# Hand the low-half split of one early MoE weight unit from the vector queue to the GpSimd queue, and tidy two constant lists

A Trainium2 kernel in raw Bass, reviewed for correctness before it was run.

## The reference

~~~python
import math
import jax, jax.numpy as jnp
from jax import lax
import numpy as np
D_MODEL = 1024
BATCH = 1
SEQ = 256
DEPTH = 2
HEAD_DIM = 64
BLOCK = 128
ROPE_THETA = 10000.0
EPS = 1e-6
NEG = -1e30
N_BRANCH = 3
BRANCH_WIDTH = D_MODEL // 4
SB_HEADS = BRANCH_WIDTH // HEAD_DIM
MLA_HEADS = 4
MLA_V = BRANCH_WIDTH // MLA_HEADS
MLA_NOPE = 64
MLA_ROPE = 32
MLA_Q_LORA = D_MODEL // 4
MLA_KV_LORA = D_MODEL // 8
DIL_CONFIGS = ((128, 1), (512, 4), (2048, 16))
DIL_HEADS = BRANCH_WIDTH // HEAD_DIM
SB_COLS = 3 * SB_HEADS * HEAD_DIM
MLA_COLS = MLA_Q_LORA + MLA_KV_LORA + MLA_ROPE
DIL_COLS = len(DIL_CONFIGS) * 3 * DIL_HEADS * HEAD_DIM
GATE_COLS = N_BRANCH * D_MODEL
IN_COLS = SB_COLS + MLA_COLS + DIL_COLS + GATE_COLS
N_GROUPS = 4
EXPERTS_PER_GROUP = 4
N_EXPERTS = N_GROUPS * EXPERTS_PER_GROUP
TOP_K = 2
D_EXPERT = D_MODEL // 4
kernel_name = "hybrid_sb_mla_dilated_hmoe"
def rmsnorm(x, g):
    xf = x.astype(jnp.float32)
    y = xf * lax.rsqrt(jnp.mean(xf * xf, axis=-1, keepdims=True) + EPS)
    return (y * g.astype(jnp.float32)).astype(x.dtype)
def apply_rope(x, pos):
    dim = x.shape[-1]
    inv_freq = ROPE_THETA ** (-jnp.arange(0, dim, 2, dtype=jnp.float32) / dim)
    ang = pos.astype(jnp.float32)[:, :, None, None] * inv_freq
    cos, sin = jnp.cos(ang), jnp.sin(ang)
    x1, x2 = jnp.split(x.astype(jnp.float32), 2, axis=-1)
    return jnp.concatenate([x1 * cos - x2 * sin, x1 * sin + x2 * cos], axis=-1).astype(x.dtype)
def query_blocks(t):
    b, s, h, d = t.shape
    return t.reshape(b, s // BLOCK, BLOCK, h, d).transpose(1, 0, 2, 3, 4)
def merge_blocks(t):
    nb, b, q, h, d = t.shape
    return t.transpose(1, 0, 2, 3, 4).reshape(b, nb * q, h, d)
def stick_breaking_attention(q, k, v):
    b, s, h, dh = q.shape
    scale = dh ** -0.5
    key_pos = jnp.arange(s)
    starts = jnp.arange(s // BLOCK) * BLOCK
    def one_block(args):
        q_blk, start = args
        z = jnp.einsum('bqhd,bkhd->bhqk', q_blk, k, preferred_element_type=jnp.float32) * scale
        qpos = start + jnp.arange(BLOCK)
        strict = key_pos[None, :] < qpos[:, None]
        log_beta = jax.nn.log_sigmoid(z)
        log_one_minus = jnp.where(strict, jax.nn.log_sigmoid(-z), 0.0)
        after = lax.cumsum(log_one_minus, axis=3, reverse=True) - log_one_minus
        w = jnp.where(strict, jnp.exp(log_beta + after), 0.0)
        return jnp.einsum('bhqk,bkhd->bqhd', w.astype(v.dtype), v)
    return merge_blocks(lax.map(one_block, (query_blocks(q), starts)))
def mla_attention(c_q, c_kv, k_rope_raw, pos, g_q_lat, w_uq, g_kv_lat, w_ukv):
    b, s, _ = c_q.shape
    q = (rmsnorm(c_q, g_q_lat) @ w_uq).reshape(b, s, MLA_HEADS, MLA_NOPE + MLA_ROPE)
    q_nope = q[..., :MLA_NOPE]
    q_rope = apply_rope(q[..., MLA_NOPE:], pos)
    kv = (rmsnorm(c_kv, g_kv_lat) @ w_ukv).reshape(b, s, MLA_HEADS, MLA_NOPE + MLA_V)
    k_nope, v = kv[..., :MLA_NOPE], kv[..., MLA_NOPE:]
    k_rope = apply_rope(k_rope_raw[:, :, None, :], pos)[:, :, 0]
    scale = (MLA_NOPE + MLA_ROPE) ** -0.5
    key_pos = jnp.arange(s)
    starts = jnp.arange(s // BLOCK) * BLOCK
    def one_block(args):
        qn, qr, start = args
        sc = (jnp.einsum('bqhd,bkhd->bhqk', qn, k_nope, preferred_element_type=jnp.float32)
              + jnp.einsum('bqhd,bkd->bhqk', qr, k_rope, preferred_element_type=jnp.float32)) * scale
        qpos = start + jnp.arange(BLOCK)
        causal = key_pos[None, :] <= qpos[:, None]
        p = jax.nn.softmax(jnp.where(causal, sc, NEG), axis=-1)
        return jnp.einsum('bhqk,bkhd->bqhd', p.astype(v.dtype), v)
    return merge_blocks(lax.map(one_block, (query_blocks(q_nope), query_blocks(q_rope), starts)))
def dilated_group_attention(q, k, v, window, dilation):
    b, s, h, dh = q.shape
    L = window // dilation
    s_pad = -(-s // window) * window
    n = s_pad // dilation
    nb = n // L
    def strided_blocks(t):
        t = jnp.pad(t, ((0, 0), (0, s_pad - s), (0, 0), (0, 0)))
        t = t.reshape(b, n, dilation, h, dh).transpose(0, 2, 1, 3, 4)
        return t.reshape(b, dilation, nb, L, h, dh)
    qb, kb, vb = strided_blocks(q), strided_blocks(k), strided_blocks(v)
    prev = lambda t: jnp.pad(t, ((0, 0), (0, 0), (1, 0), (0, 0), (0, 0), (0, 0)))[:, :, :-1]
    kw = jnp.concatenate([prev(kb), kb], axis=3)
    vw = jnp.concatenate([prev(vb), vb], axis=3)
    sc = jnp.einsum('brnqhd,brnkhd->brnhqk', qb, kw, preferred_element_type=jnp.float32) * (dh ** -0.5)
    a = jnp.arange(L)[:, None]
    c = jnp.arange(2 * L)[None, :]
    band = (c >= a) & (c <= a + L)
    has_prev = jnp.arange(nb) > 0
    valid = band[None] & ((c >= L)[None] | has_prev[:, None, None])
    sc = jnp.where(valid[None, None, :, None], sc, NEG)
    lse = jax.nn.logsumexp(sc, axis=-1)
    p = jnp.exp(sc - lse[..., None])
    o = jnp.einsum('brnhqk,brnkhd->brnqhd', p.astype(v.dtype), vw)
    o = o.reshape(b, dilation, n, h, dh).transpose(0, 2, 1, 3, 4).reshape(b, s_pad, h, dh)[:, :s]
    lse = lse.transpose(0, 1, 2, 4, 3).reshape(b, dilation, n, h).transpose(0, 2, 1, 3).reshape(b, s_pad, h)[:, :s]
    return o, lse
def hybrid_mixer(h, pos, w_in, g_q_lat, w_uq, g_kv_lat, w_ukv, w_branch, w_out):
    b, s, _ = h.shape
    proj = h @ w_in
    sb, mla, dil, gate_logits = jnp.split(
        proj, [SB_COLS, SB_COLS + MLA_COLS, SB_COLS + MLA_COLS + DIL_COLS], axis=-1)
    sb = sb.reshape(b, s, 3, SB_HEADS, HEAD_DIM)
    o_a = stick_breaking_attention(sb[:, :, 0], sb[:, :, 1], sb[:, :, 2])
    c_q, c_kv, k_rope_raw = jnp.split(mla, [MLA_Q_LORA, MLA_Q_LORA + MLA_KV_LORA], axis=-1)
    o_b = mla_attention(c_q, c_kv, k_rope_raw, pos, g_q_lat, w_uq, g_kv_lat, w_ukv)
    dil = dil.reshape(b, s, len(DIL_CONFIGS), 3, DIL_HEADS, HEAD_DIM)
    outs, lses = [], []
    for gi, (window, dilation) in enumerate(DIL_CONFIGS):
        qg = apply_rope(dil[:, :, gi, 0], pos)
        kg = apply_rope(dil[:, :, gi, 1], pos)
        o_g, lse_g = dilated_group_attention(qg, kg, dil[:, :, gi, 2], window, dilation)
        outs.append(o_g)
        lses.append(lse_g)
    alpha = jax.nn.softmax(jnp.stack(lses, axis=0), axis=0)
    o_c = jnp.sum(alpha[..., None] * jnp.stack(outs, axis=0).astype(jnp.float32), axis=0).astype(h.dtype)
    branches = jnp.stack([o_a.reshape(b, s, BRANCH_WIDTH),
                          o_b.reshape(b, s, BRANCH_WIDTH),
                          o_c.reshape(b, s, BRANCH_WIDTH)], axis=2)
    branch_d = jnp.einsum('bsnc,ncd->bsnd', branches, w_branch)
    gates = jax.nn.sigmoid(gate_logits.reshape(b, s, N_BRANCH, D_MODEL).astype(jnp.float32)).astype(h.dtype)
    merged = jnp.sum(gates * branch_d, axis=2)
    return merged @ w_out
def hierarchical_moe(h, w_group_router, b_group_router, w_expert_router, b_expert_router,
                     w_gate, w_up, w_down):
    b, s, d = h.shape
    t = h.reshape(b * s, d)
    group_logits = (t @ w_group_router).astype(jnp.float32) + b_group_router.astype(jnp.float32)
    group_prob = jax.nn.softmax(group_logits, axis=-1)
    g_top = jnp.argmax(group_logits, axis=-1)
    p_group = jnp.take_along_axis(group_prob, g_top[:, None], axis=-1)
    expert_logits = ((t @ w_expert_router).astype(jnp.float32)
                     + b_expert_router.astype(jnp.float32)).reshape(-1, N_GROUPS, EXPERTS_PER_GROUP)
    in_group = jnp.take_along_axis(expert_logits, g_top[:, None, None], axis=1)[:, 0]
    top_logit, top_i = lax.top_k(in_group, TOP_K)
    top_p = jax.nn.softmax(top_logit, axis=-1)
    expert_ids = g_top[:, None] * EXPERTS_PER_GROUP + top_i
    weights = p_group * top_p
    combine = jnp.sum(jax.nn.one_hot(expert_ids, N_EXPERTS, dtype=jnp.float32) * weights[..., None], axis=1)
    hid = jax.nn.silu(jnp.einsum('td,edf->tef', t, w_gate)) * jnp.einsum('td,edf->tef', t, w_up)
    out = jnp.einsum('tef,efd->td', hid * combine[:, :, None].astype(hid.dtype), w_down)
    return out.reshape(b, s, d)
def setup_inputs(seed: int = 0) -> dict:
    key = jax.random.key(seed)
    ks = jax.random.split(key, 24)
    f32 = jnp.float32
    def nrm(k, shape, fan_in):
        return jax.random.normal(k, shape, f32) * (fan_in ** -0.5)
    def gain(k, shape):
        return 1.0 + 0.02 * jax.random.normal(k, shape, f32)
    x = jax.random.normal(ks[0], (BATCH, SEQ, D_MODEL), f32)
    offset = jax.random.randint(ks[1], (BATCH, 1), 0, 4096, dtype=jnp.int32)
    positions = offset + jnp.arange(SEQ, dtype=jnp.int32)[None, :]
    return {
        "x": x,
        "positions": positions,
        "g_mix": gain(ks[2], (DEPTH, D_MODEL)),
        "w_in": nrm(ks[3], (DEPTH, D_MODEL, IN_COLS), D_MODEL),
        "g_q_lat": gain(ks[4], (DEPTH, MLA_Q_LORA)),
        "w_uq": nrm(ks[5], (DEPTH, MLA_Q_LORA, MLA_HEADS * (MLA_NOPE + MLA_ROPE)), MLA_Q_LORA),
        "g_kv_lat": gain(ks[6], (DEPTH, MLA_KV_LORA)),
        "w_ukv": nrm(ks[7], (DEPTH, MLA_KV_LORA, MLA_HEADS * (MLA_NOPE + MLA_V)), MLA_KV_LORA),
        "w_branch": nrm(ks[8], (DEPTH, N_BRANCH, BRANCH_WIDTH, D_MODEL), BRANCH_WIDTH),
        "w_out": nrm(ks[9], (DEPTH, D_MODEL, D_MODEL), D_MODEL),
        "g_ffn": gain(ks[10], (DEPTH, D_MODEL)),
        "w_group_router": nrm(ks[11], (DEPTH, D_MODEL, N_GROUPS), D_MODEL),
        "b_group_router": 0.01 * jax.random.normal(ks[12], (DEPTH, N_GROUPS), f32),
        "w_expert_router": nrm(ks[13], (DEPTH, D_MODEL, N_EXPERTS), D_MODEL),
        "b_expert_router": 0.01 * jax.random.normal(ks[14], (DEPTH, N_EXPERTS), f32),
        "w_gate": nrm(ks[15], (DEPTH, N_EXPERTS, D_MODEL, D_EXPERT), D_MODEL),
        "w_up": nrm(ks[16], (DEPTH, N_EXPERTS, D_MODEL, D_EXPERT), D_MODEL),
        "w_down": nrm(ks[17], (DEPTH, N_EXPERTS, D_EXPERT, D_MODEL), D_EXPERT),
        "g_final": gain(ks[18], (D_MODEL,)),
    }
def reference(x, positions, g_mix, w_in, g_q_lat, w_uq, g_kv_lat, w_ukv, w_branch, w_out, g_ffn,
              w_group_router, b_group_router, w_expert_router, b_expert_router,
              w_gate, w_up, w_down, g_final):
    for l in range(DEPTH):
        h = rmsnorm(x, g_mix[l])
        x = x + hybrid_mixer(h, positions, w_in[l], g_q_lat[l], w_uq[l], g_kv_lat[l], w_ukv[l],
                             w_branch[l], w_out[l])
        h = rmsnorm(x, g_ffn[l])
        x = x + hierarchical_moe(h, w_group_router[l], b_group_router[l], w_expert_router[l],
                                 b_expert_router[l], w_gate[l], w_up[l], w_down[l])
    return rmsnorm(x, g_final)
_drawn_inputs = setup_inputs
def setup_inputs(seed=0):
    import zlib
    import numpy as np
    out = dict(_drawn_inputs(seed))
    spreads = {}
    factors = {'g_q_lat': 8.0,
     'g_kv_lat': 6.711,
     'b_group_router': 3.814,
     'b_expert_router': 4.615,
     'g_final': 2.904}
    for name, (base, spread) in spreads.items():
        noise = np.random.default_rng([zlib.crc32(name.encode()), seed]).standard_normal(out[name].shape)
        drawn = base * np.exp(spread * noise) if base else spread * noise
        out[name] = __import__('jax').numpy.asarray(drawn.astype(out[name].dtype))
    for name, factor in factors.items():
        out[name] = (out[name] * factor).astype(out[name].dtype)
    return out
~~~

## The kernel before

This version passed the check below.

Parts that the change does not touch are left out, as marked.

~~~python
import numpy as np
D_MODEL = 1024
SEQ = 256
DEPTH = 2
HEAD = 64
THETA = 10000.0
EPS = 1e-6
NEG = -1e30
P = 128
TILES = SEQ // P
CHUNKS = D_MODEL // P
BRANCHES = 3
WIDTH = D_MODEL // 4
HEADS = WIDTH // HEAD
NOPE, ROPE = 64, 32
MLA_QK = NOPE + ROPE
GROUPS, PER_GROUP = 4, 4
EXPERTS = GROUPS * PER_GROUP
DIL = ((128, 1), (512, 4), (2048, 16))
UNIT = CHUNKS * WIDTH
RAW_SLOTS = 4
SPLIT_SLOTS = 3
MIX = ["sbq", "sbk", "cq", "ckv", "sbv", "kr", "d0q", "d0k", "d0v", "uq", "d1q", "ukv",
       "d1k", "d1v", "d2q", "d2k", "d2v"]
MIX += [f"gate{i}" for i in range(6)] + ["branch0"] + [f"gate{i}" for i in range(6, 12)]
MIX += ["branch1", "branch2"] + [f"out{i}" for i in range(4)]
FILL = {"ckv": CHUNKS * 128, "kr": CHUNKS * MLA_QK, "uq": 2 * HEADS * MLA_QK, "ukv": 512}
MIX_UNITS = len(MIX)
MOE = ["A0", "B0", "A1", "B1", "D0", "A2", "B2", "D1", "A3", "B3", "D2", "D3"]
DOWN_LOW = {"pool": [(0, 0), (0, 1), (2, 0)], "dve": [(1, 0), (1, 1), (2, 1)]}
MOE_SPLIT = [name for name in MOE if name[0] != "D"]
GROUP_UNITS = len(MOE_SPLIT)
MOE_UNITS = GROUPS * GROUP_UNITS
MOE_SLOTS = SPLIT_SLOTS + 1
DOWN_SLOTS = PER_GROUP
assert MIX_UNITS % RAW_SLOTS == MIX_UNITS % SPLIT_SLOTS == 0
assert GROUP_UNITS % RAW_SLOTS == GROUP_UNITS % MOE_SLOTS == 0
PJ = [(f"norm{c}", "dve") for c in range(4)]
PJ += [(n, "act") for n in ("sbq", "sbk", "cq", "ckv", "sbv", "kr", "d0q")]
PJ += [(n, "act") for n in ("d0k", "d0v", "uq0", "uq1", "d1q", "ukv0", "ukv1", "ukvv", "d1k", "d1v", "d2q",
                            "d2k", "d2v")]
PJ += [(f"gate{i}", "act") for i in range(6)] + [(f"branch0_{j}", "dve") for j in range(4)]
PJ += [(f"gate{i}", "act") for i in range(6, 12)]
PJ += [(f"branch{n}_{j}", "dve") for n in (1, 2) for j in range(4)]
PJ += [(f"moe_norm{c}", "dve") for c in range(4)] + [("logits", "dve"), ("rank", "dve")]
PJ_INDEX = {name: i for i, (name, _) in enumerate(PJ)}
PJ_BANKS = 3
PJ_TOTAL = {who: sum(w == who for _, w in PJ) for who in ("act", "dve")}
LAST_FILL = [{"uq": "uq1", "ukv": "ukvv"}.get(name, f"{name}_3" if name[:6] == "branch" else name)
             for name in MIX[:-4]]
ROTATIONS = ["kr", "d0q", "d0k", "uq0", "uq1", "d1q", "d1k", "d2q", "d2k"]
ROPE_PLACES = 3
SWAP_BLOCKS = {name: [(64, 80, 16), (80, 64, 16)] if name in ("kr", "uq0", "uq1") else
               [(row, row ^ 32, 32) for row in range(0, P, 32)] for name in ROTATIONS}
JOBS = [("mla", h, None) for h in range(HEADS)] + [("dil", h, b) for h in range(HEADS) for b in range(2)]
CONST = {}
_at = 0
for _name, _n in (("ident", 128), ("ones", 128), ("minus_half", 4), ("freq64", 1), ("freq96", 1), ("signed64", 1),
                  ("signed96", 1), ("before", 128),
                  ("later", 128), ("iota", 128),
                  ("sb_mask", 256), ("mla_mask", 384), ("dil_mask0", 384), ("dil_mask1", 768),
                  ("first4", 4), ("first16", 16)):
    CONST[_name] = (_at, _at + _n)
    _at += _n
CONST_COLS = _at
FRONT_COLS = CONST["before"][0]
PARAM = {"g_mix": (0, 8), "g_ffn": (8, 16), "g_q": (16, 18), "g_kv": (18, 19), "router": (19, 179),
         "bias": (179, 199)}
PARAM_COLS = 199
DVE_LAYER_STEPS = 55
ACT_LAYER_STEPS = 2
def build(nc, x, positions, mix_weights, moe_weights, params, g_final, constants, out):
    import concourse.bass as bass
    from concourse import mybir
    from contextlib import ExitStack
    F32, F32R, I32 = mybir.dt.float32, mybir.dt.float32r, mybir.dt.int32
    ALU, ACT, AX = mybir.AluOpType, mybir.ActivationFunctionType, mybir.AxisListType
    cursor = [(nc.sbuf_base + 63) // 64 * 64]
    def place(name, shape, dtype=F32, at=None):
        size = 4 * int(np.prod(shape[1:]))
        if at is None:
            at = cursor[0]
            cursor[0] += (size + 31) // 32 * 32
        return nc.alloc_sbuf_tensor_at(name, shape, dtype, offset=at), at
    raw, _ = place("raw", [P, RAW_SLOTS, UNIT])
    w_hi, _ = place("w_hi", [P, SPLIT_SLOTS, UNIT], F32R)
    w_lo, _ = place("w_lo", [P, SPLIT_SLOTS, UNIT], F32R)
    xt, _ = place("xt", [P, TILES, D_MODEL])
    hn, hn_at = place("hn", [P, TILES, D_MODEL])
    o_hi, o_lo = [None] * 3, [None] * 3
    for n in (1, 2):
        o_hi[n], _ = place(f"o_hi{n}", [P, 2, SEQ], F32R, hn_at + (n - 1) * 4096)
        o_lo[n], _ = place(f"o_lo{n}", [P, 2, SEQ], F32R, hn_at + (n - 1) * 4096 + 2048)
    hTf, hTf_at = place("hTf", [P, CHUNKS, SEQ])
    lat, _ = place("lat", [P, 3, SEQ], F32, hTf_at)
    lat_sq, _ = place("lat_sq", [P, 3, SEQ], F32, hTf_at + 3072)
    lat_diag, _ = place("lat_diag", [P, 4, P], F32, hTf_at + 6144)
    xgf, _ = place("xgf", [P, CHUNKS, P], F32, hTf_at)
    norm_diag, _ = place("norm_diag", [P, TILES, P], F32, hTf_at + 6144)
    merged, _ = place("merged", [P, CHUNKS, SEQ], F32, hTf_at)
    hT_hi, hh_at = place("hT_hi", [P, CHUNKS, SEQ], F32R)
    hT_lo, hl_at = place("hT_lo", [P, CHUNKS, SEQ], F32R)
    m_hi, _ = place("m_hi", [P, CHUNKS, SEQ], F32R, hh_at)
    m_lo, _ = place("m_lo", [P, CHUNKS, SEQ], F32R, hl_at)
    xg_hi, _ = place("xg_hi", [P, CHUNKS, P], F32R, hh_at)
# ... lines 106 to 132 left out
    o_lo[0], _ = place("o_lo0", [P, 2, SEQ], F32R)
    sbq, sbq_at = place("sbq", [P, 2, SEQ])
    sbk, _ = place("sbk", [P, 2, SEQ])
    sbv, _ = place("sbv", [P, TILES, WIDTH])
    probs, _ = place("probs", [P, 2, 768], F32, sbq_at)
    pT, pT_at = place("pT", [P, 6, P])
    kr, _ = place("kr", [P, SEQ], F32, pT_at)
    swapped = [place(f"swapped{i}", [P, 2, SEQ], F32, at)[0]
               for i, at in enumerate((pT_at + 1024, hTf_at + 3072, hTf_at + 6144))]
# ... lines 142 to 178 left out
    def exact(name):
        return exact_cst[:, ("ident", "before", "ones").index(name), :]
    def param(name):
        a, b = PARAM[name]
        return par[:, a:b]
    ctx = ExitStack()
    with ctx:
        ps = ctx.enter_context(nc.psum_tensor("ps", [P, 8, 512], F32))
        def sem(name):
            return ctx.enter_context(nc.semaphore(name))
        OV = ps[:, 3, :]
        SC = ps[:, 4:6, :].rearrange("p b n -> p (b n)")
        TR = ps[:, 6:8, :].rearrange("p b n -> p (b n)")
        GU = [ps[:, 0, :], ps[:, 1, :]]
        HT = [ps[:, 2, 0:256], ps[:, 3, 0:256]]
        SELT, SCOMB = ps[:, 2, 256:512], ps[:, 3, 256:256 + PER_GROUP]
        TR2 = ps[:, 6:8, 0:256]
        def alone(eng, sem_, value):
            eng.wait_ge(sem_, value)
            eng.sem_inc(waits_carried, 1)
# ... lines 199 to 256 left out
        def pj_emptied(name):
            i = PJ_INDEX[name]
            who = PJ[i][1]
            return who, sum(w == who for _, w in PJ[:i + 1])
        def moe_slot(v):
            slot = v % MOE_SLOTS
            return (extra_hi[:, :], extra_lo[:, :]) if slot == SPLIT_SLOTS else (w_hi[:, slot, :], w_lo[:, slot, :])
# ... lines 264 to 272 left out
        def _(sp):
            def load(n, slot, src, width):
                sp.wait_ge(split_lo, n + 1)
                sp.dma_start(raw[:, slot, 0:width], src).then_inc(weights_landed[slot], 16)
            def load_down(e, src, q=None):
                if q is None:
# ... lines 279 to 322 left out
        def _(act):
            def split(u, width=UNIT, hi=None):
                slot = u % RAW_SLOTS
                hi = w_hi[:, u % SPLIT_SLOTS, :] if hi is None else hi
                act.wait_ge(weights_landed[slot], 16 * (landed + u // RAW_SLOTS + 1))
                act.activation(hi[:, 0:width], raw[:, slot, 0:width], ACT.Copy).then_inc(split_hi, 1)
            act.dma_start(cst[:, 0:FRONT_COLS], constants[:, 0:FRONT_COLS]).then_inc(front_landed, 16)
            act.dma_start(pos_i[:, :], positions.broadcast_to([P, SEQ])).then_inc(pos_landed, 16)
# ... lines 331 to 347 left out
            with act.Fori(0, DEPTH) as layer:
# ... lines 349 to 351 left out
                def full(name):
                    act.wait_ge(pj_full, layer * len(PJ) + PJ_INDEX[name] + 1)
                def after(u):
                    if u < MIX_UNITS - 4:
                        full(LAST_FILL[u])
                    elif u < MIX_UNITS - 1:
                        act.wait_ge(out_used, layer * 3 + u - (MIX_UNITS - 4) + 1)
                    else:
                        act.wait_ge(mix_full, layer + 1)
# ... lines 361 to 397 left out
                after(3)
                act.activation(lat_sq[:, 2, :], pj("ckv")[:, 0:SEQ], ACT.Square).then_inc(lat_sq_ready, 1)
                copy("ckv", lat[:, 2, :], pj("ckv")[:, 0:SEQ])
                act.wait_ge(act_chain, layer * ACT_LAYER_STEPS + 1)
# ... lines 402 to 502 left out
                def ahead(q, v):
                    n = v + SPLIT_SLOTS
                    landed = act.snap((layer + 1) * (MIX_UNITS // RAW_SLOTS) + q * (GROUP_UNITS // RAW_SLOTS))
                    act.wait_ge(weights_landed[n % RAW_SLOTS], 16 * (landed + n // RAW_SLOTS + 1))
                    act.activation(moe_slot(n)[0], raw[:, n % RAW_SLOTS, :], ACT.Copy).then_inc(split_hi, 1)
                def group(r, g, last):
                    q = act.snap(r * GROUPS + g)
# ... lines 510 to 564 left out
                one_pass(before, True)
                alone(act, routed, layer + 2)
                end = act.value_load(rounds[0:1, 0:1], min_val=0, max_val=2 * DEPTH)
                with act.If(end - before - 1):
# ... lines 569 to 571 left out
        def _(pool):
            def rsqrt(out_, in_, exponent):
                return pool.tensor_tensor(out_, in_, exponent, ALU.pow)
            def norm_rstd(n):
                alone(pool, squares_ready, TILES * (n + 1))
                pool.tensor_scalar(stat[:, 2:4], stat[:, 0:2], 1.0 / D_MODEL, EPS, ALU.mult,
                                   ALU.add).then_inc(pool_chain, 1)
                pool.wait_ge(pool_chain, n + 1)
                rsqrt(stat[:, 4:6], stat[:, 2:4], const("minus_half")[:, 0:2]).then_inc(rstd_ready, 1)
            angle_steps = [0]
            def step(ins):
# ... lines 583 to 588 left out
            step(pool.tensor_copy(pos_f[:, :], pos_i[:, :]))
            for i, freq in enumerate(("signed64", "signed96", "freq64", "freq96")):
                ins = pool.tensor_scalar(tables[:, i, :], pos_f[:, :], const(freq), None, ALU.mult)
            step(ins)
# ... lines 593 to 596 left out
            step(pool.tensor_scalar(turns[:, :, :], turns[:, :, :], 12582912.0, None, ALU.add))
            step(pool.tensor_scalar(turns[:, :, :], turns[:, :, :], 12582912.0, None, ALU.subtract))
            parts = [6.25, 0.033203125]
            parts.append(float(np.float32(two_pi - sum(parts))))
            for part in parts:
                step(pool.tensor_scalar(full_turns[:, :, :], turns[:, :, :], part, None, ALU.mult))
                step(pool.tensor_tensor(tables[:, :, :], tables[:, :, :], full_turns[:, :, :], ALU.subtract))
            step(pool.tensor_scalar(tables[:, 2:4, :], tables[:, 2:4, :], 0.25 * two_pi, None, ALU.add))
            pool.tensor_scalar(tables[:, :, :], tables[:, :, :], 3.1415925, -3.1415925, ALU.min,
                               ALU.max).then_inc(angles_ready, 1)
            with pool.Fori(0, DEPTH) as layer:
                alone(pool, routed, layer + 1)
                before = pool.value_load(rounds[0:1, 0:1], min_val=0, max_val=2 * DEPTH)
                def rotate(name, dst, rows, cos, sin):
                    i = ROTATIONS.index(name)
                    landed, of_layer = swaps_landed(i)
                    alone(pool, swapped_landed[i % ROPE_PLACES], 16 * (layer * of_layer + landed))
                    alone(pool, tables_ready, 1)
                    if i == 0:
                        alone(pool, lat_rstd, layer + 1)
                    else:
                        alone(pool, roped, layer * len(ROTATIONS) + i)
                    h = dst.shape[1]
                    other = swapped[i % ROPE_PLACES][rows, 0:h, :]
                    table = lambda k: rope[k][rows, :].unsqueeze(1).broadcast_to([dst.shape[0], h, SEQ])
                    pool.tensor_tensor(other, other, table(sin), ALU.mult)
                    pool.tensor_tensor(dst, dst, table(cos), ALU.mult).then_inc(rope_chain, 1)
                    alone(pool, rope_chain, layer * len(ROTATIONS) + i + 1)
                    return pool.tensor_tensor(dst, dst, other, ALU.add)
                pool.wait_ge(lat_var, layer + 1)
                rsqrt(stat[:, 60:64], stat[:, 56:60], const("minus_half")).then_inc(lat_rstd, 1)
                rows = slice(NOPE, MLA_QK)
                rotate("kr", kr[rows, :].unsqueeze(1), rows, "cos96", "sin96").then_inc(kr_roped, 1)
                alone(pool, kr_roped, layer + 1)
                pool.tensor_copy(mk[rows, :, :],
                                 kr[rows, :].unsqueeze(1).broadcast_to([ROPE, HEADS, SEQ])).then_inc(roped, 1)
                for name, dst in (("d0q", dq[0]), ("d0k", dk[0]), ("uq0", mq[rows, 0:2, :]), ("uq1", mq[rows, 2:4, :]),
                                  ("d1q", dq[1]), ("d1k", dk[1]), ("d2q", dq[2]), ("d2k", dk[2])):
                    if name[0] == "u":
                        ins = rotate(name, dst, rows, "cos96", "sin96")
                    else:
                        ins = rotate(name, dst[:, :, :], slice(0, P), "cos64", "sin64")
                    ins.then_inc(roped, 1)
                for j in range(4):
                    alone(pool, pj_dve, layer * PJ_TOTAL["dve"] + pj_emptied(f"branch1_{j}")[1])
                    m = merged[:, 2 * j:2 * j + 2, :]
                    pool.tensor_tensor(m, m, gates[:, 1, 2 * j:2 * j + 2, :], ALU.add).then_inc(pair_merged, 1)
                norm_rstd(layer * 2 + 1)
                def low_downs(r):
                    with pool.Fori(0, GROUPS) as g:
                        q = pool.snap(r * GROUPS + g)
                        for e, f in DOWN_LOW["pool"]:
                            alone(pool, down_hi_ready, 6 * q + 2 * e + f + 1)
                            cols = slice(f * D_MODEL, (f + 1) * D_MODEL)
                            pool.tensor_tensor(down_lo[:, e, cols], w_down[:, e, cols], down_hi[f][:, :].bitcast(F32),
                                               ALU.subtract).then_inc(pool_down_ready, 1)
                low_downs(before)
                alone(pool, routed, layer + 2)
                end = pool.value_load(rounds[0:1, 0:1], min_val=0, max_val=2 * DEPTH)
                with pool.If(end - before - 1):
                    low_downs(pool.snap(before + 1))
                norm_rstd(layer * 2 + 2)
        @block.vector
        def _(dve):
            steps = {"layer": 0}
            def link(ins, base):
                steps["layer"] += 1
                ins.then_inc(dve_chain, 1)
                dve.wait_ge(dve_chain, base + steps["layer"])
            setup = [0]
            def slink(ins):
                setup[0] += 1
                ins.then_inc(setup_chain, 1)
                dve.wait_ge(setup_chain, setup[0])
            def split(n, u, width=UNIT, slots=None):
                dve.wait_ge(split_hi, n + 1)
                hi, lo = slots or (w_hi[:, u % SPLIT_SLOTS, :], w_lo[:, u % SPLIT_SLOTS, :])
                dve.tensor_tensor(lo[:, 0:width], raw[:, u % RAW_SLOTS, 0:width],
                                  hi[:, 0:width].bitcast(F32), ALU.subtract).then_inc(split_lo, 1)
            dve.memset(stat[:, :], 1.0).then_inc(stat_cleared, 1)
            slink(dve.memset(rounds_f[:, :], 0.0))
            dve.tensor_copy(rounds[:, :], rounds_f[:, :]).then_inc(routed, 1)
            dve.wait_ge(params_landed, 16)
            for t in range(TILES):
                dve.wait_ge(x_landed[t], 16)
            def normed(n):
                dve.wait_ge(rstd_ready, n + 1)
                for t in range(TILES):
                    ins = dve.tensor_scalar(hn[:, t, :], xt[:, t, :], stat[:, 4 + t:5 + t], None, ALU.mult)
                return ins
            with dve.Fori(0, DEPTH) as layer:
                steps["layer"] = 0
                alone(dve, routed, layer + 1)
                before = dve.value_load(rounds[0:1, 0:1], min_val=0, max_val=2 * DEPTH)
                first = dve.snap(layer * MIX_UNITS + before * MOE_UNITS)
                base = dve.snap(layer * DVE_LAYER_STEPS)
                def chain(ins):
                    link(ins, base)
                def full(name):
                    dve.wait_ge(pj_full, layer * len(PJ) + PJ_INDEX[name] + 1)
                def after(u):
                    split(first + u + SPLIT_SLOTS, u + SPLIT_SLOTS, slot_width(u + SPLIT_SLOTS))
                def scaled_transposes(c):
                    full(f"norm{c}")
# ... lines 701 to 708 left out
                for t in range(TILES):
                    ins = dve.tensor_scalar(norm_diag[:, t, :], const("ident"), stat[:, 4 + t:5 + t], None, ALU.mult)
                ins.then_inc(norm_diag_ready, 1)
                chain(dve.tensor_copy(par[:, :], all_params[:, layer, :]))
                def low_hT(c):
                    dve.wait_ge(hT_hi_ready, layer * 4 + c + 1)
                    dve.tensor_tensor(hT_lo[:, 2 * c:2 * c + 2, :], hTf[:, 2 * c:2 * c + 2, :],
                                      hT_hi[:, 2 * c:2 * c + 2, :].bitcast(F32), ALU.subtract).then_inc(hT_ready, 1)
                for c in range(4):
                    scaled_transposes(c)
# ... lines 719 to 724 left out
                with dve.If(1 - layer):
                    for u in range(1, SPLIT_SLOTS):
                        split(u, u)
                    dve.wait_ge(const_landed, 16)
# ... lines 729 to 738 left out
                dve.wait_ge(softplus_ready, layer + 1)
                chain(dve.tensor_tensor(sb_b[:, :], sb_b[:, :], sb_a[:, :], ALU.subtract))
                after(4)
                for z, lo, hi, _ in blocks:
# ... lines 743 to 759 left out
                for i in range(4):
                    ins = dve.tensor_scalar(lat_diag[:, i, :], const("ident"), stat[:, 60 + i:61 + i], None, ALU.mult)
                ins.then_inc(diag_ready, 1)
                dve.wait_ge(lat_spread, layer + 1)
# ... lines 764 to 769 left out
                dve.tensor_tensor(lat_lo[:, :, :], lat[:, :, :], lat_hi[:, :, :].bitcast(F32),
                                  ALU.subtract).then_inc(lat_ready, 1)
                after(7)
                dve.wait_ge(after_full, layer + 1)
# ... lines 774 to 782 left out
                def low_o(n):
                    dve.wait_ge(o_hi_ready, layer * BRANCHES + n + 1)
                    dve.tensor_tensor(o_lo[n][:, :, :], OV.rearrange("p (c t) -> p c t", c=2),
                                      o_hi[n][:, :, :].bitcast(F32), ALU.subtract).then_inc(o_ready, 1)
                low_o(0)
                for u in range(10, 16):
# ... lines 789 to 825 left out
                def low_merged(j):
                    dve.wait_ge(m_hi_ready, layer * 4 + j + 1)
                    dve.scalar_tensor_tensor(out=m_lo[:, 2 * j:2 * j + 2, :], in0=merged[:, 2 * j:2 * j + 2, :],
                                             scalar=0.5, in1=m_hi[:, 2 * j:2 * j + 2, :].bitcast(F32),
                                             op0=ALU.mult, op1=ALU.subtract).then_inc(m_ready, 1)
                masked(0)
                after(16)
# ... lines 833 to 888 left out
                dve.wait_ge(ghot_ready, layer + 1)
                dve.tensor_tensor(g1[:, :, :], group_logits, over(32, GROUPS), ALU.subtract)
                by_group = lambda a: a.rearrange("p t (g e) -> p t g e", e=PER_GROUP)
                wide = lambda a: a.unsqueeze(3).broadcast_to([P, TILES, GROUPS, PER_GROUP])
# ... lines 893 to 903 left out
                def top_two():
# ... lines 905 to 907 left out
                    chain(first_largest(hot2[:, :, :], el[:, :, :], 42, r1[:, :, :], EXPERTS))
                    dve.tensor_tensor(stat[:, 36:38], stat[:, 42:44], stat[:, 40:42], ALU.subtract).then_inc(route_max, 1)
                def token_weights():
                    dve.wait_ge(route_exp, layer + 1)
# ... lines 912 to 924 left out
                def select(g):
                    for t in range(TILES):
                        ins = dve.tensor_scalar(sel[:, t, :].bitcast(F32R), const("iota"),
                                                slot_of[:, bass.ds(g + t * GROUPS, 1)], None, ALU.is_equal)
                    ins.then_inc(sel_ready, 1)
# ... lines 930 to 938 left out
                def low_gathered(q, i):
                    dve.wait_ge(xg_hi_ready, 2 * q + i + 1)
                    half_ = slice(4 * i, 4 * i + 4)
                    dve.tensor_tensor(xg_lo[:, half_, :], xgf[:, half_, :], xg_hi[:, half_, :].bitcast(F32),
                                      ALU.subtract).then_inc(xg_ready, 1)
                def ahead(q, v):
                    n = v + SPLIT_SLOTS
                    split((layer + 1) * MIX_UNITS + q * GROUP_UNITS + n, n, slots=moe_slot(n))
                def group(r, g, last):
                    q = dve.snap(r * GROUPS + g)
# ... lines 949 to 960 left out
                    def low_hidden(e):
                        dve.wait_ge(hidT_hi_ready, 3 * q + e + 1)
                        dve.tensor_tensor(hidT_lo[:, :, :], HT[e % 2].rearrange("p (c s) -> p c s", s=P),
                                          hidT_hi[:, :, :].bitcast(F32), ALU.subtract).then_inc(hidT_lo_ready, 1)
                    def low_down(expert):
                        for e, f in DOWN_LOW["dve"]:
                            if e == expert:
                                dve.wait_ge(down_hi_ready, 6 * q + 2 * e + f + 1)
                                cols = slice(f * D_MODEL, (f + 1) * D_MODEL)
                                dve.tensor_tensor(down_lo[:, e, cols], w_down[:, e, cols],
                                                  down_hi[f][:, :].bitcast(F32), ALU.subtract).then_inc(dve_down_ready, 1)
                    hidden(0)
                    ahead(q, 1)
                    low_hidden(0)
                    ahead(q, 2)
                    ahead(q, 3)
                    hidden(1)
                    if not last:
                        select(g + 1)
                        group_weights(g + 1)
                    low_down(1)
                    low_hidden(1)
                    ahead(q, 4)
                    ahead(q, 5)
                    hidden(2)
                    ahead(q, 6)
                    if not last:
                        gathered(q + 1, 0)
                        gathered(q + 1, 1)
                        dve.wait_ge(scomb_full, q + 2)
                        dve.tensor_copy(next_scomb[:, :], SCOMB).then_inc(next_scomb_ready, 1)
                    low_down(2)
                    low_hidden(2)
                    hidden(3)
                    ahead(q, 7)
                    if not last:
                        low_gathered(q + 1, 0)
                        low_gathered(q + 1, 1)
                        dve.wait_ge(hid_ready, q * PER_GROUP + PER_GROUP)
                        dve.wait_ge(next_scomb_ready, next_scombs + 1)
                        dve.tensor_copy(scomb[:, :], next_scomb[:, :]).then_inc(scomb_ready, 1)
                    for n in range(2):
                        dve.wait_ge(y_hi_ready, 2 * q + n + 1)
                        cols = slice(n * 512, (n + 1) * 512)
                        dve.tensor_tensor(y_lo[:, cols], SC[:, cols], y_hi[:, cols].bitcast(F32),
                                          ALU.subtract).then_inc(y_ready, 1)
                    if not last:
                        ahead(q, GROUP_UNITS)
                    for n in range(2):
                        dve.wait_ge(scatter_full, 2 * q + n + 1)
                        cols = slice(n * 512, (n + 1) * 512)
                        for t, (acc, done) in enumerate(((TR, x_moe_first), (SC, x_moe))):
                            ins = dve.tensor_tensor(xt[:, t, cols], xt[:, t, cols], acc[:, cols], ALU.add)
                            if n == 1:
                                ins.then_inc(done, 1)
                def one_pass(r, first_of_layer=False):
                    q = dve.snap(r * GROUPS)
                    select(0)
                    if first_of_layer:
                        top_two()
                        after(MIX_UNITS - 1)
                    for i in range(2):
                        gathered(q, i)
                        low_gathered(q, i)
                    if first_of_layer:
                        token_weights()
                    group_weights(0)
                    if first_of_layer:
                        count_passes()
                    ahead(q, 0)
                    dve.wait_ge(scomb_full, q + 1)
                    dve.tensor_copy(scomb[:, :], SCOMB).then_inc(scomb_ready, 1)
                    with dve.Fori(0, GROUPS - 1) as g:
                        group(r, g, False)
                    group(r, GROUPS - 1, True)
                    dve.tensor_scalar(slot_of[:, :], slot_of[:, :], -float(P), None, ALU.add).then_inc(dve_pchain, 1)
                    alone(dve, dve_pchain, r + 1)
                one_pass(before, True)
                alone(dve, routed, layer + 2)
                end = dve.value_load(rounds[0:1, 0:1], min_val=0, max_val=2 * DEPTH)
                with dve.If(end - before - 1):
                    one_pass(dve.snap(before + 1))
            dve.wait_ge(rstd_ready, 2 * DEPTH + 1)
            dve.wait_ge(gfin_landed, 16)
            for t in range(TILES):
                ins = dve.scalar_tensor_tensor(out=hn[:, t, :], in0=xt[:, t, :], scalar=stat[:, 4 + t:5 + t],
                                               in1=gfin[:, :], op0=ALU.mult, op1=ALU.mult)
                ins.then_inc(out_ready, 1)
        @block.tensor
        def _(pe):
            def product(out_, lhs, rhs, start, stop, **kw):
                pe.matmul(out_, lhs[1], rhs[0], start=start, stop=False, **kw)
                pe.matmul(out_, lhs[0], rhs[1], start=False, stop=False, **kw)
                return pe.matmul(out_, lhs[0], rhs[0], start=False, stop=stop, **kw)
            def weights(u, width, cols):
                slot = u % SPLIT_SLOTS
                return tuple(w[:, slot, 0:width].rearrange("p (k n) -> p k n", n=cols) for w in (w_hi, w_lo))
            def at(pair, *index):
                return tuple(w[(slice(None), *index)] for w in pair)
            def use(n):
                pe.wait_ge(split_lo, RAW_SLOTS + n + 1)
            pe.wait_ge(front_landed, 16)
            hT, o, m = (hT_hi, hT_lo), list(zip(o_hi, o_lo)), (m_hi, m_lo)
            with pe.Fori(0, DEPTH) as layer:
                alone(pe, routed, layer + 1)
                before = pe.value_load(rounds[0:1, 0:1], min_val=0, max_val=2 * DEPTH)
                first = pe.snap(layer * MIX_UNITS + before * MOE_UNITS)
                def bank(name):
                    i = PJ_INDEX[name]
                    if i >= PJ_BANKS:
                        who, count = pj_emptied(PJ[i - PJ_BANKS][0])
                        pe.wait_ge({"act": pj_act, "dve": pj_dve}[who], layer * PJ_TOTAL[who] + count)
                    return pj(name)
                def project(u, fills, cols, act_in=hT, chunks=CHUNKS, wait=None, between=None):
                    w = weights(u, chunks * cols, cols)
# ... lines 1076 to 1108 left out
                for c in range(4):
                    b = bank(f"norm{c}")
                    for i in range(2):
                        for t in range(TILES):
                            ins = pe.transpose(b[:, i * SEQ + t * P:i * SEQ + (t + 1) * P],
                                               xt[:, t, (2 * c + i) * P:(2 * c + i + 1) * P], const("ident"))
                    ins.then_inc(pj_full, 1)
                    if c == 2:
                        pe.wait_ge(norm_diag_ready, layer + 1)
                        pe.matmul(OV[:, 0:SEQ], const("ones"), norm_diag[:, :, :].rearrange("p a b -> p (a b)"),
                                  start=True, stop=True).then_inc(rstd_spread, 1)
                features("sbq", wait=lambda k: pe.wait_ge(hT_ready, layer * 4 + k // 2 + 1))
                features("sbk")
                features("cq")
                act_has("sbk")
                for h in range(HEADS):
                    pe.matmul(SC[:, place_of(h) * SEQ:(place_of(h) + 1) * SEQ], sbk[half(h), h // 2, 0:P],
                              sbq[half(h), h // 2, :], start=True, stop=True)
                for h in range(HEADS):
                    ins = pe.matmul(TR[:, 512 * (h % 2) + (h // 2) * P:512 * (h % 2) + (h // 2 + 1) * P],
                                    sbk[half(h), h // 2, P:SEQ], sbq[half(h), h // 2, P:SEQ], start=True, stop=True)
                ins.then_inc(z_full, 1)
                project(MIX.index("ckv"), [("ckv", [(0, P, 0)])], P)
                tokens("sbv")
                project(MIX.index("kr"), [("kr", [(0, MLA_QK, 0)])], MLA_QK)
                pe.wait_ge(lat_sq_ready, layer + 1)
                for t in range(TILES):
                    for c in range(3):
                        col = TILES * (c // 2) + t
                        ins = pe.matmul(OV[:, col:col + 1], lat_sq[:, c, t * P:(t + 1) * P], const("ones")[:, 0:1],
                                        start=c != 1, stop=c != 0)
                ins.then_inc(lat_full, 1)
                features("d0q")
                features("d0k")
                pe.wait_ge(diag_ready, layer + 1)
                pe.matmul(OV, const("ones"), lat_diag[:, :, :].rearrange("p a b -> p (a b)"), start=True,
                          stop=True).then_inc(lat_spread, 1)
                pe.wait_ge(strict_ready, layer + 1)
                near, far = sb_c[:, 0:1024], sb_c[:, 1024:1536]
                for i in range(2):
                    pe.matmul(SC[:, i * 512:(i + 1) * 512], const("later"), near[:, i * 512:(i + 1) * 512],
                              start=True, stop=False)
                    pe.matmul(SC[:, i * 512:(i + 1) * 512].rearrange("p (h t) -> p h t", t=SEQ)[:, :, P:SEQ],
                              const("ones"), far[:, i * 256:(i + 1) * 256].rearrange("p (h t) -> p h t", t=P),
                              start=False, stop=True)
                for i in range(2):
                    ins = pe.matmul(TR[:, 512 * i:512 * i + 256], const("later"), far[:, i * 256:(i + 1) * 256],
                                    start=True, stop=True)
                ins.then_inc(after_full, 1)
                tokens("d0v")
                pe.wait_ge(lat_ready, layer + 1)
                latq = (lat_hi[:, 0:2, :], lat_lo[:, 0:2, :])
                project(MIX.index("uq"), [(f"uq{i}", [((2 * i + h) * MLA_QK, MLA_QK, h * SEQ) for h in range(2)])
                                          for i in range(2)], HEADS * MLA_QK, act_in=latq, chunks=2)
                features("d1q")
                pe.wait_ge(w_ready, layer + 1)
                for h in range(HEADS):
                    to = OV[half(h), (h // 2) * SEQ:(h // 2 + 1) * SEQ]
                    cols = slice(h * HEAD, (h + 1) * HEAD)
                    i = place_of(h)
                    pe.matmul(to, sbv[:, 0, cols], sb_b[:, i * SEQ:(i + 1) * SEQ], start=True, stop=False)
                    ins = pe.matmul(to[:, P:SEQ], sbv[:, 1, cols], sb_b[:, 1024 + i * P:1024 + (i + 1) * P],
                                    start=False, stop=True)
# ... lines 1172 to 1490 left out
def kernel(**inputs):
# ... lines 1492 to 1501 left out
    args = [nc.dram_tensor(name, a.shape, mybir.dt.from_np(a.dtype), kind="ExternalInput").ap()
            for name, a in arrays.items()]
    out = nc.dram_tensor("out", (SEQ, D_MODEL), mybir.dt.float32, kind="ExternalOutput").ap()
# ... lines 1505 to 1508 left out
~~~

## The change

Each weight unit counted on `split_lo` is split into a float32r high half on ScalarE and a low remainder on VectorE. At the start of a layer's MoE, the third unit's remainder sat on VectorE's routing path, just before the gathers. The change lets the GpSimd queue form that remainder once it has produced the FFN norm's reciprocal root. VectorE only checks the shared split count before it continues with the fourth unit. The `PJ` and `CONST` lists are merged without changing their order.

~~~diff
--- before.py
+++ after.py
@@ -35,11 +35,10 @@
 DOWN_SLOTS = PER_GROUP
 assert MIX_UNITS % RAW_SLOTS == MIX_UNITS % SPLIT_SLOTS == 0
 assert GROUP_UNITS % RAW_SLOTS == GROUP_UNITS % MOE_SLOTS == 0
 PJ = [(f"norm{c}", "dve") for c in range(4)]
-PJ += [(n, "act") for n in ("sbq", "sbk", "cq", "ckv", "sbv", "kr", "d0q")]
-PJ += [(n, "act") for n in ("d0k", "d0v", "uq0", "uq1", "d1q", "ukv0", "ukv1", "ukvv", "d1k", "d1v", "d2q",
-                            "d2k", "d2v")]
+PJ += [(n, "act") for n in ("sbq", "sbk", "cq", "ckv", "sbv", "kr", "d0q", "d0k", "d0v", "uq0", "uq1", "d1q",
+                            "ukv0", "ukv1", "ukvv", "d1k", "d1v", "d2q", "d2k", "d2v")]
 PJ += [(f"gate{i}", "act") for i in range(6)] + [(f"branch0_{j}", "dve") for j in range(4)]
 PJ += [(f"gate{i}", "act") for i in range(6, 12)]
 PJ += [(f"branch{n}_{j}", "dve") for n in (1, 2) for j in range(4)]
 PJ += [(f"moe_norm{c}", "dve") for c in range(4)] + [("logits", "dve"), ("rank", "dve")]
@@ -54,11 +53,10 @@
                [(row, row ^ 32, 32) for row in range(0, P, 32)] for name in ROTATIONS}
 JOBS = [("mla", h, None) for h in range(HEADS)] + [("dil", h, b) for h in range(HEADS) for b in range(2)]
 CONST = {}
 _at = 0
-for _name, _n in (("ident", 128), ("ones", 128), ("minus_half", 4), ("freq64", 1), ("freq96", 1), ("signed64", 1),
-                  ("signed96", 1), ("before", 128),
-                  ("later", 128), ("iota", 128),
+for _name, _n in (("ident", 128), ("ones", 128), ("minus_half", 4), ("freq64", 1), ("freq96", 1),
+                  ("signed64", 1), ("signed96", 1), ("before", 128), ("later", 128), ("iota", 128),
                   ("sb_mask", 256), ("mla_mask", 384), ("dil_mask0", 384), ("dil_mask1", 768),
                   ("first4", 4), ("first16", 16)):
     CONST[_name] = (_at, _at + _n)
     _at += _n
@@ -641,8 +639,12 @@
                     alone(pool, pj_dve, layer * PJ_TOTAL["dve"] + pj_emptied(f"branch1_{j}")[1])
                     m = merged[:, 2 * j:2 * j + 2, :]
                     pool.tensor_tensor(m, m, gates[:, 1, 2 * j:2 * j + 2, :], ALU.add).then_inc(pair_merged, 1)
                 norm_rstd(layer * 2 + 1)
+                third = SPLIT_SLOTS - 1
+                alone(pool, split_hi, (layer + 1) * MIX_UNITS + before * MOE_UNITS + third + 1)
+                pool.tensor_tensor(moe_slot(third)[1], raw[:, third % RAW_SLOTS, :], moe_slot(third)[0].bitcast(F32),
+                                   ALU.subtract).then_inc(split_lo, 1)
                 def low_downs(r):
                     with pool.Fori(0, GROUPS) as g:
                         q = pool.snap(r * GROUPS + g)
                         for e, f in DOWN_LOW["pool"]:
@@ -1017,17 +1019,17 @@
                     q = dve.snap(r * GROUPS)
                     select(0)
                     if first_of_layer:
                         top_two()
-                        after(MIX_UNITS - 1)
                     for i in range(2):
                         gathered(q, i)
                         low_gathered(q, i)
                     if first_of_layer:
                         token_weights()
                     group_weights(0)
                     if first_of_layer:
                         count_passes()
+                        dve.wait_ge(split_lo, RAW_SLOTS + (layer + 1) * MIX_UNITS + before * MOE_UNITS + SPLIT_SLOTS)
                     ahead(q, 0)
                     dve.wait_ge(scomb_full, q + 1)
                     dve.tensor_copy(scomb[:, :], SCOMB).then_inc(scomb_ready, 1)
                     with dve.Fori(0, GROUPS - 1) as g:
~~~

## The check

The check is the build for the chip, then a run in the instruction-level simulator with its race detector on. The run must end, and the outputs must be finite and agree with the reference within bounds. The ways it can end:

A. it passes
B. a data race: two accesses to the same memory (SBUF, PSUM or DRAM) that nothing orders, a PSUM bank conflict among them
C. a semaphore race: a wait that different increments can meet, or an increment or clear that is not ordered with a wait and can change what the wait sees
D. deadlock or hang: instructions wait on each other for ever, whether the build finds the cycle, the simulator stops, or the run times out
E. NaN or inf turns up in an output or on the way
F. wrong values: finite, but they differ from the reference by more than the check allows
G. a read of memory that was never written or still holds another tile's data, or an access out of bounds
H. the build refuses the kernel: no space, an operand or instruction that the hardware rules do not allow, or a check of the builder such as low-precision accumulation
I. the chip stops the program with an error

## The review, before the run

**Same unit, same slots.** `MIX` has 17+6+1+6+2+4 = 36 entries and `MOE_UNITS` is 4·8 = 32.
- The removed `after(MIX_UNITS - 1)` handled n = first+38, `raw` slot 38%4 = 2 and `w_hi`/`w_lo` slot 38%3 = 2.
- The new Pool code has `third` = 2, so it reads `raw[:, 2, :]`. `moe_slot(2)` is not the extra slot, so it uses `w_hi`/`w_lo` slot 2.
- Its wait, `(layer + 1) * MIX_UNITS + before * MOE_UNITS + third + 1`, equals the old `n + 1`.
- A second pass adds no Pool split. Its first three units still come from the last group's `ahead(q, 5..7)`, and the new DVE wait is under `first_of_layer`.

**Data hazards on slot 2.**
- `w_lo` slot 2 was last read by PE for out3. ScalarE splits unit 38 only after `act.wait_ge(mix_full, layer + 1)`, and Pool waits on that split's `split_hi`, so the write follows PE's reads.
- `raw` slot 2 is covered by ScalarE's wait on `weights_landed`, then by `split_hi`.
- Unit 42 reuses `raw` slot 2. Its load waits for `split_lo` 43 (layer 0), which is Pool's increment.
- ScalarE overwrites `w_hi` slot 2 only after that load has landed, so Pool's read of `w_hi` is protected as well.
- PE's `use` waits `RAW_SLOTS + n + 1`, which is 43 for this unit.

**`split_lo` now has two incrementing engines.** This deserves the least trust, because the waits count increments without naming who made them.
- Upper side: DVE waits for 4+36+32·before+3, which is 43 in layer 0, before `ahead(q, 0)`. Its increment to 44 therefore cannot pass Pool's increment to 43.
- Lower side: DVE's increments for units 36 and 37 (to 41 and 42) must precede Pool's. If Pool ran first, PE could take an unwritten `w_lo`, and SP could reload a `raw` slot that DVE still reads.
- What can order them is Pool's position after `norm_rstd(layer * 2 + 1)`. That waits on `squares_ready`, the squares need the mixer residual in `xt`, and that residual comes from PSUM, which Pool cannot read.
- If DVE runs `after(33)` and `after(34)` before its residual add, in-order completion plus the squares chain orders 41 and 42 before 43. The kernel already relies on in-order completion wherever only the last `ins` of a loop increments.
- Those two calls are in lines not shown. ScalarE's high halves for them need only `out_used` 2 and 3, both available before `mix_full`. `after(32)` must precede `mix_full` anyway, because it supplies out3. Only `after(35)` needs `mix_full`, and it is the one that had been deferred. The natural layout is the safe one. A layout with `after(34)` behind the residual would be a semaphore race.

**Deadlock.** Pool's new wait needs only ScalarE's unit 38. The old DVE code required that split before `gathered`, so ScalarE reaches it without any xg work. Unit 38's load needs `split_lo` 39, which is unit 34. Pool's earlier outputs, including the reciprocal root, are already issued. DVE's new wait needs only Pool. No cycle appears.

**Lost ordering on DVE.** Dropping the wait on `split_hi` removes one acquire of ScalarE before `gathered`. ScalarE's squares still reach DVE through `rstd_ready`, `low_gathered` waits `xg_hi_ready`, and the router reads of `hTf` finish before the logits are used. No dependent access was found in the visible code.

**Legality and numerics.** All operands are SBUF. The fp32 minus bitcast-float32r subtract has the same form as Pool's `down_lo` work. Shapes are `[128, 2048]` on all three operands, and the full width matches the old unit. Two-register wait values already appear in DVE's `ahead`. The Trainium skill's page "GPSIMD Engine Reference" puts completion after all eight cores' writes have landed, so the attached increment is a valid signal.

**List edits.** `PJ` and `CONST` keep identical order and lengths.

A 0.75, B 0.04, C 0.13, D 0.03, E 0.005, F 0.02, G 0.01, H 0.01, I 0.005

Forecast: A

## The result

The version passed the check.

## Which parts matter

Each of these was run through the same check:

- the change without its part at lines 39 to 41 (from `PJ += [(n, "act") for n in ("sbq", "sbk", "cq", "ckv", "sbv", "kr", "d`) of the kernel before: passed the check
- the change without its part at lines 645 to 645 (from `def low_downs(r):`) of the kernel before: deadlocked ("DeadlockException: Deadlock detected! / simulate(): machine quiescent with 31 timeline(s) still parked — deadlock: /   core 0 I-1519: parked on SemWait { wait: SyncWait { sync_type: semaphore, id: 198, ant_name: Some("ht_full"), wait_mode: sem_ge_reg, wait_value: None, wait_reg: Some("Activation_tmp_1503") }, receive_overhead_ns: 8 }")
- the change without its part at lines 1030 to 1030 (from `ahead(q, 0)`) of the kernel before: failed with a semaphore race ("SemaphoreRace: DVE (I-3012) increments semaphore 117:split_lo from 43 to 44 and is not ordered after SP (I-6977)'s wait for it >= 43, which can be met by Pool (I-2175) (incremented it to 43) and also by this update: on hardware the wait may pass after either.")

## Why

The change moves one split to another engine and keeps its place in the count. `MIX` has 36 entries, so the removed `after(MIX_UNITS - 1)` split unit 38 of layer 0. Pool's `third` = 2 names the same unit: `raw` slot 2 (38 % 4) and `w_hi`/`w_lo` slot 2 (38 % 3, and `moe_slot(2)`). Its wait on `split_hi` is 36 + 32·`before` + 3, which is 39 when `before` is 0, the `n + 1` that DVE used to wait for. Waiting for `third` instead of `third + 1` would let Pool read a high half not yet written (not run).

**The count above Pool's step.** `split_lo` carries a lead of `RAW_SLOTS`, as PE's `pe.wait_ge(split_lo, RAW_SLOTS + n + 1)` shows. Units 0 to 38 therefore bring it to 43, and unit 39 brings it to 44. Two engines now count finished splits on it, and a count does not say who made it. The guard is `dve.wait_ge(split_lo, RAW_SLOTS + (layer + 1) * MIX_UNITS + before * MOE_UNITS + SPLIT_SLOTS)`, which is 43 in layer 0, placed before `ahead(q, 0)`. DVE cannot add unit 39 until Pool has added unit 38.

The run without that wait decides this point. It failed with a semaphore race on `split_lo`: DVE's step "from 43 to 44" was not ordered after SP's wait for 43, which Pool's update or DVE's could meet. In `load`, 43 is the wait for unit 42, which refills `raw` slot 2. If DVE's update met it, SP could overwrite the slot while Pool still read it. By `use`, PE's wait for unit 38 is also 43, and it could pass before Pool had written `w_lo`. A guard without the `RAW_SLOTS` term would already hold at 39 and order nothing (not run).

**The guard needs its supplier.** In the run without Pool's part, the count stops at 4 + 38 = 42. In DVE's code the guard comes first and the next increment, `ahead(q, 0)`, comes after it, so DVE waits for a step that only its own later code could make. That run deadlocked with 31 timelines parked. The message prints a wait on `ht_full` with an Activation register. The lines between that wait and `split_lo` are not shown.

With Pool's part present, Pool comes after `norm_rstd(layer * 2 + 1)` and needs ScalarE's high half of unit 38. The old DVE code also required that high half before the gathers, so it does not depend on them.

**The count below Pool's step.** Units 36 and 37, still on DVE, must be counted to 41 and 42 before Pool's increment. The likely order is that DVE issues those splits before the residual whose squares `norm_rstd` awaits through `alone(pool, squares_ready, TILES * (n + 1))`. The whole version passed with the race detector on, but those calls are not printed and no run isolates this side.

**Totals.** Pool adds one increment per layer where DVE lost one. `one_pass` runs the guard only under `first_of_layer`. A second pass gets its first three units from `ahead(q, 5)` to `ahead(q, 7)` of the last group, so Pool owes it none. Whether the checked inputs took a second pass is not shown.

**List edits.** Order and lengths are unchanged. The run without the `PJ` edit also passed. The `CONST` edit was not run apart.

## On a chip

The Trainium skill's "GPSIMD Engine Reference" says a Pool write counts as complete once it has landed in SBUF, which supports using Pool's increment as the signal. Its "SBUF — State Buffer" says a DVE instruction with two SBUF inputs and a GpSimd instruction that reads SBUF contend for a shared port pair, and the later one to start waits for the other to finish, so the time gained by the move is open. No chip run is shown, so the ordering below Pool's step rests on the simulator's pass alone.

## The review in hindsight

The forecast was right. The deciding step was the upper-side count: "DVE waits for 4+36+32·before+3, which is 43 in layer 0, before `ahead(q, 0)`. Its increment to 44 therefore cannot pass Pool's increment to 43." The run without that wait failed at exactly this place, with the same two numbers and the same two engines. The review had also marked the shared `split_lo` as the place deserving the least trust and put most of its doubt on C, the class that run fell into.

The slot arithmetic was sound too: it linked unit 42's load to value 43, the SP wait that the race message names. "DVE's new wait needs only Pool" agrees with the deadlock seen when Pool's part was left out.

The lower side was reasoned, not proved. The review said what would make it safe and what would break it, and the pass agrees with the safe reading without showing the line. Its support for DVE completing in order, "The kernel already relies on in-order completion", is an analogy and not a check of this chain. That is a limit of the argument and did not change the result.

## What to carry to other kernels

When one step of a counted stream moves to a second engine, a threshold no longer says whose increment met it. Check that the first engine waits for the moved increment before making its next one, and that every earlier increment is ordered before the moved one. Work the threshold out with every starting credit, here the `RAW_SLOTS` lead, and confirm that the new increment and the new wait come as a pair: in the runs above, one without the other gave a deadlock or a semaphore race.
